# A change to a kernel

A Trainium2 kernel in raw Bass. Each change is traced through the code before it is run; then its result is given, and at the end why.

## The inputs

From the reference program:

~~~python
D_MODEL = 1024
BATCH = 1
SEQ = 1024
DEPTH = 1
DEC_BATCH = 1
DEC_SEQ = 32
PAST_LEN = 512
CHUNK = 64
N_META = 16
D_RG = 1024
N_RG_HEADS = 16
RG_HEAD_DIM = D_RG // N_RG_HEADS
RG_CONV = 4
RG_C = 8.0
D_CV = 1024
CV_CONV = 31
D_MIX = D_RG + D_CV
D_IN = 2 * D_RG + 3 * D_CV
EPS = 1e-6
kernel_name = 'hymba_rglru_conformer_stream_step'
_drawn_inputs = setup_inputs
def setup_inputs(seed: int = 0) -> dict:
    key = jax.random.key(seed)
    ks = jax.random.split(key, 24)
    f32 = jnp.float32
    nrm = lambda k, s, sc: jax.random.normal(k, s, f32) * sc
    u = jax.random.uniform(ks[12], (DEPTH, D_RG), f32, 0.9, 0.999)
    a0 = u ** (1.0 / RG_C)
    lam = jnp.log(a0) - jnp.log1p(-a0)
    return {
        'x_prompt': nrm(ks[0], (BATCH, SEQ, D_MODEL), 1.0),
        'x_sample': nrm(ks[1], (DEC_BATCH, DEC_SEQ, D_MODEL), 1.0),
        'state_rg_h': nrm(ks[2], (DEPTH, DEC_BATCH, D_RG), 0.5),
        'state_rg_conv': nrm(ks[3], (DEPTH, DEC_BATCH, RG_CONV - 1, D_RG), 1.0),
        'state_cv_conv': nrm(ks[4], (DEPTH, DEC_BATCH, CV_CONV - 1, D_CV), 0.5),
        'meta_tokens': nrm(ks[5], (N_META, D_MODEL), 1.0),
        'pre_norm_g': 1.0 + nrm(ks[6], (DEPTH, D_MODEL), 0.02),
        'w_in': nrm(ks[7], (DEPTH, D_MODEL, D_IN), D_MODEL ** -0.5),
        'rg_conv_w': nrm(ks[8], (DEPTH, RG_CONV, D_RG), RG_CONV ** -0.5),
        'rg_conv_b': nrm(ks[9], (DEPTH, D_RG), 0.02),
        'rg_wa': nrm(ks[10], (DEPTH, N_RG_HEADS, RG_HEAD_DIM, RG_HEAD_DIM), RG_HEAD_DIM ** -0.5),
        'rg_ba': nrm(ks[11], (DEPTH, D_RG), 0.02),
        'rg_wx': nrm(ks[13], (DEPTH, N_RG_HEADS, RG_HEAD_DIM, RG_HEAD_DIM), RG_HEAD_DIM ** -0.5),
        'rg_bx': nrm(ks[14], (DEPTH, D_RG), 0.02),
        'rg_lambda': lam,
        'cv_conv_w': nrm(ks[15], (DEPTH, CV_CONV, D_CV), CV_CONV ** -0.5),
        'cv_conv_b': nrm(ks[16], (DEPTH, D_CV), 0.02),
        'cv_ln_g': 1.0 + nrm(ks[17], (DEPTH, D_CV), 0.02),
        'cv_ln_b': nrm(ks[18], (DEPTH, D_CV), 0.02),
        'cv_w_pw2': nrm(ks[19], (DEPTH, D_CV, D_CV), D_CV ** -0.5),
        'cv_b_pw2': nrm(ks[20], (DEPTH, D_CV), 0.02),
        'w_out': nrm(ks[21], (DEPTH, D_MIX, D_MODEL), D_MIX ** -0.5),
        'post_norm_g': 1.0 + nrm(ks[22], (DEPTH, D_MODEL), 0.02),
    }
def setup_inputs(seed=0):
    import zlib
    import numpy as np
    out = dict(_drawn_inputs(seed))
    spreads = {}
    factors = {'rg_ba': 8.0,
     'rg_bx': 8.0,
     'cv_conv_b': 2.737,
     'cv_ln_g': 4.788,
     'cv_ln_b': 5.623,
     'cv_b_pw2': 3.459,
     'post_norm_g': 3.99}
    for name, (base, spread) in spreads.items():
        noise = np.random.default_rng([zlib.crc32(name.encode()), seed]).standard_normal(out[name].shape)
        drawn = base * np.exp(spread * noise) if base else spread * noise
        out[name] = __import__('jax').numpy.asarray(drawn.astype(out[name].dtype))
    for name, factor in factors.items():
        out[name] = (out[name] * factor).astype(out[name].dtype)
    return out
~~~

## The kernel

This version passes the check below. Parts that the changes do not touch are left out, as marked.

~~~python
from contextlib import ExitStack
import numpy as np
import concourse.bass as bass
from concourse import mybir
from concourse.alu_op_type import AluOpType as ALU
F32 = mybir.dt.float32
F32R = mybir.dt.float32r
ACT = mybir.ActivationFunctionType
P = 128
D = 1024
KT = D // P
META, SEQ, DEC = 16, 1024, 32
T = META + SEQ + DEC
TO = SEQ + DEC
EPS = 1e-6
XCH = [(0, 358), (358, 358), (716, 356)]
OCH = 352
assert sum(n for _, n in XCH) == T and 3 * OCH == TO
RW = 4
RPAD = RW - 1
R_SAMPLE_IN = RPAD + META + SEQ + RPAD
R_LEN = 1080
R_CH = R_LEN // 3
# ... lines 24 to 26 left out
CW = 31
CPAD = CW - 1
V_SAMPLE_IN = CPAD + META + SEQ + CPAD
V_IN = V_SAMPLE_IN + DEC
C_LEN = SEQ + CPAD + DEC
C_SAMPLE = SEQ + CPAD
C_CH = C_LEN // 3
# ... lines 34 to 37 left out
Q_CW, Q_BA, Q_BX, Q_SP, Q_NSP = PAR, PAR + CW, PAR + CW + 1, PAR + CW + 2, PAR + CW + 3
PARQ = Q_NSP + 1
O_HP, O_HS, O_RP, O_RS, O_CP, O_CS = 0, 1, 2, 5, 8, 38
NOUT = O_CS + CPAD
# ... lines 42 to 44 left out
ORDER = {s: i for i, s in enumerate(SECTIONS)}
# ... lines 46 to 48 left out
X_BANK = [0, 2, 6]
LAST_GR_BANK = [7, 0, 3]
PW_BANK = [4, 0]
# ... lines 52 to 58 left out
YCH = [(0, 384), (384, 384), (768, 288)]
def build(nc, x_prompt, x_sample, state_rg_h, state_rg_conv, state_cv_conv, meta_tokens, pre_norm_g,
          w_in, rg_conv_w, rg_conv_b, rg_wa, rg_ba, rg_wx, rg_bx, rg_lambda, cv_conv_w, cv_conv_b,
# ... lines 62 to 64 left out
    def take(nbytes):
        at = top[0]
        top[0] = at + (nbytes + 31) // 32 * 32
        assert top[0] <= nc.sbuf_usable_end, (top[0], nc.sbuf_usable_end)
        return at
    def at(name, shape, dt, offset):
        return nc.alloc_sbuf_tensor_at(name, [P] + shape, dt, offset=offset)
    def new(name, shape, dt=F32):
        return at(name, shape, dt, take(4 * int(np.prod(shape))))
    act_hi_at = top[0]
    act_hi = new("act_hi", [KT, T], F32R)
    act_lo = new("act_lo", [KT, T], F32R)
    conv_at = take(4 * KT * C_LEN)
    conv_out = at("conv_out", [KT, C_LEN], F32, conv_at)
    yc_lo = at("yc_lo", [KT, C_LEN], F32R, conv_at)
    wstage_at = take(2 * 4 * D)
    wstage = at("wstage", [2, KT, P], F32, wstage_at)
    w_hi = new("w_hi", [2, KT, P], F32R)
    w_lo = new("w_lo", [2, KT, P], F32R)
    w2_at = take(2 * 4 * D)
    w2_hi = at("w2_hi", [KT, P], F32R, w2_at)
    w2_lo = at("w2_lo", [KT, P], F32R, w2_at + 4 * D)
# ... lines 87 to 90 left out
    WHI = [w_hi[:, 0], w_hi[:, 1], w2_hi[:, :, :]]
    WLO = [w_lo[:, 0], w_lo[:, 1], w2_lo[:, :, :]]
    arena = top[0]
    def phase(start):
        spot = [start]
        def put(name, shape, dt=F32):
            o = spot[0]
            spot[0] = (o + 4 * int(np.prod(shape)) + 31) // 32 * 32
            assert spot[0] <= nc.sbuf_usable_end, (name, spot[0], nc.sbuf_usable_end)
            return at(name, shape, dt, o)
# ... lines 101 to 112 left out
    rg_xl = at("rg_xl", [R_LEN], F32R, arena + 2 * 4 * R_LEN)
# ... lines 114 to 116 left out
    y_rg = put("y_rg", [TO])
    silu_gc = put("silu_gc", [TO])
    gate_w = put("gate_w", [2, KT, 64])
# ... lines 120 to 133 left out
    par_rows = at("par_rows", [D], F32, arena)
    put2, spot2 = phase(cv_bufs)
    sqs = put2("sqs", [4, C_LEN])
    rstd_at = spot2[0]
    rstd_b = put2("rstd_b", [C_LEN])
    silu_l = at("silu_l", [2, TO], F32, cv_bufs)
    state_rows = at("state_rows", [D], F32, rstd_at)
    assert arena + 4 * KT * TO <= cv_bufs
    yr = at("yr", [KT, TO], F32, arena)
    yr_lo = at("yr_lo", [KT, TO], F32R, arena)
    put3, _ = phase(arena + 4 * KT * TO)
    o_tok = put3("o_tok", [9, D])
    rs_o = put3("rs_o", [2, 9])
    put4, spot = phase(w2_at)
# ... lines 148 to 153 stand in the diff
    silu_spill = nc.dram_tensor("silu_spill", [KT, P, TO], F32, kind="Internal").ap()
    yr_spill = nc.dram_tensor("yr_spill", [KT, P, TO], F32, kind="Internal").ap()
    ctx = ExitStack()
    with ctx:
        def sem(name):
            return ctx.enter_context(nc.semaphore(name))
        x_loaded = [sem(f"x_loaded{i}") for i in range(4)]
        g_loaded = sem("g_loaded")
        par_loaded = sem("par_loaded")
        gatew_loaded = sem("gatew_loaded")
        consts = sem("consts")
        x_ss = sem("x_ss")
        x_rt = sem("x_rt")
# ... lines 167 to 179 left out
        w_los = sem("w_los")
# ... lines 181 to 225 left out
        var_done = sem("var_done")
        ln_rstd = sem("ln_rstd")
        z_done = sem("z_done")
        ln_silu = sem("ln_silu")
        v_hi = sem("v_hi")
        v_hi_dve = sem("v_hi_dve")
        v_lo = [sem("v_lo0"), sem("v_lo1")]
        st_turned = sem("st_turned")
        st_rows = sem("st_rows")
        st_out = sem("st_out")
        silu_loaded = [sem("silu_loaded0"), sem("silu_loaded1")]
        pw = sem("pw")
# ... lines 238 to 243 stand in the diff
        o_copied = sem("o_copied")
        o_sq = sem("o_sq")
        o_ssq = sem("o_ssq")
        ss_done = sem("ss_done")
        o_turned = sem("o_turned")
        o_placed = sem("o_placed")
        ss_root = sem("ss_root")
        ss_rs = sem("ss_rs")
        o_scaled = sem("o_scaled")
        y_ready = [sem("y_ready_dve"), sem("y_ready_pool")]
        xr_loaded = [sem(f"xr_loaded{j}") for j in range(3)]
        y_stored = sem("y_stored")
# ... lines 256 to 266 left out
        NX = len(x_tiles)
# ... lines 268 to 273 left out
        par_src = [(P_CW, cv_conv_w[0]), (P_RW, rg_conv_w[0]), (P_RB, rg_conv_b), (P_BA, rg_ba),
# ... lines 275 to 284 left out
        def _(sp):
            def load_x(t):
                for row, src, r0, n in x_tiles[t]:
                    if t >= 4:
                        sp.wait_ge(x_normed, t - 3)
                    sp.dma_start(x_in[row:row + n, t % 4, :], src[r0:r0 + n, :]).then_inc(x_loaded[t % 4], 16)
            def load_w(slot, src):
                sp.dma_start(wstage[:, slot], src).then_inc(w_loaded[slot], 16)
# ... lines 293 to 302 left out
            for t in range(4, NX):
                load_x(t)
            sp.wait_ge(w_los, 1)
            load_w(0, w_in_cols("x", 0))
            sp.wait_ge(w_los, 2)
            load_w(1, w_in_cols("v", 1))
            sp.wait_ge(w_los, 3)
            load_w(0, w_in_cols("g", 1))
            def loop_loads(c, fst, last):
                sp.wait_ge(w_los, c * NS + 4)
                after_reg_wait()
                load_w(0, w_in_cols("gr", c))
                sp.wait_ge(w_los, c * NS + 5)
                after_reg_wait()
                load_w(1, w_in_cols("gc", c))
                sp.wait_ge(w_los, c * NS + 6)
                after_reg_wait()
                load_w(1, w_in_cols("gr", KT - 1) if last else w_in_cols("v", c + 2))
                sp.wait_ge(w_los, c * NS + 7)
                after_reg_wait()
                load_w(0, w_in_cols("x", c + 1))
                sp.wait_ge(w_los, c * NS + 8)
# ... lines 325 to 337 left out
            sp.wait_ge(w_los, N_IN - 1)
            load_w(0, w_pw_v[:, :, 0:P])
            sp.wait_ge(w_los, N_IN)
# ... lines 341 to 353 left out
            with sp.Fori(0, 2) as p:
                for h in range(2):
                    sp.wait_ge(yc, p * 2 + h + 1)
# ... lines 357 to 367 left out
            for h in range(2):
                sp.wait_ge(yc, 4 + h + 1)
# ... lines 370 to 379 left out
            for n in range(2):
                c0, rows = flat[n]
                sp.dma_start(x_res0[0:rows, n], xp_v[c0:c0 + rows, :]).then_inc(xr_loaded[0], 16)
            sp.wait_ge(half_done, KT)
            for n in range(2, 9):
                c0, rows = flat[n]
                src, r0 = (xp_v, c0) if c0 < SEQ else (xs_v, 0)
                sp.dma_start(x_res2[0:rows, n - 2], src[r0:r0 + rows, :]).then_inc(xr_loaded[n // 3], 16)
            for n, (c0, rows) in enumerate(flat):
                dst, r0 = (y_prompt[0], c0) if c0 < SEQ else (y_sample[0], 0)
                if n % 3 < 2:
                    sp.wait_ge(y_ready[0], n // 3 * 2 + n % 3 + 1)
                else:
                    sp.wait_ge(y_ready[1], n // 3 + 1)
                sp.dma_start(dst[r0:r0 + rows, :], o_tok[0:rows, n]).then_inc(y_stored, 16)
            sp.wait_ge(y_stored, 16 * len(flat))
        @block.gpsimd
        def _(pool):
            pool.memset(ident[:, :], 0.0).then_inc(consts, 1)
            pool.memset(mean_w[:, :], 1.0 / D).then_inc(consts, 1)
            pool.memset(eps_col[:, :], EPS).then_inc(consts, 1)
            pool.memset(gate_h[:, :, :].bitcast(F32), 0.0).then_inc(consts, 1)
            pool.memset(gate_l[:, :, :].bitcast(F32), 0.0).then_inc(consts, 1)
# ... lines 403 to 415 stand in the diff
            def w_lo_part(slot, stage, n):
                pool.wait_ge(w_his, n)
                TT(WLO[slot], wstage[:, stage], WHI[slot], ALU.subtract).then_inc(w_los, 1)
            def add_one(d):
                pool.wait_ge(g_read, 2 * d + 2)
                take_wait()
                pool.tensor_scalar(tanh_g[:, :], tanh_g[:, :], 1.0, None, ALU.add).then_inc(one_added, 1)
            def conv_input(d, b):
                pool.wait_ge(v_copied, 3 * d + 3)
                pool.wait_ge(one_added, d + 1)
                for lo, hi, src in ((CPAD, CPAD + META + SEQ, tanh_g[:, 0:META + SEQ]),
                                    (V_SAMPLE_IN, V_IN, tanh_g[:, META + SEQ:T])):
                    TT(cv_in[:, b, lo:hi], src, cv_in[:, b, lo:hi], ALU.mult).then_inc(glu_done, 1)
            def rg_low(c):
# ... lines 430 to 432 left out
                TT(rg_xl[:, :], rg_x[:, :], rg_xh[:, :], ALU.subtract).then_inc(rgxl, 1)
            def y_part(c, gr_reads):
                pool.wait_ge(h_done, 2 * c + 2)
                pool.wait_ge(gr_read, gr_reads)
                TT(y_rg[:, 0:SEQ], rb[:, META:META + SEQ], y_rg[:, 0:SEQ], ALU.mult).then_inc(y_done, 1)
                TT(y_rg[:, SEQ:TO], rb[:, R_SAMPLE:R_SAMPLE + DEC], y_rg[:, SEQ:TO], ALU.mult)\
                    .then_inc(y_done, 1)
            def tile(c, b, fst, second):
# ... lines 441 to 443 left out
                w_lo_part(1, 0, c * NS + 7)
                w_lo_part(2, 0, c * NS + 8)
                rg_low(c)
                if not fst:
                    y_part(c - 1, c)
                w_lo_part(0, 0, c * NS + 9)
                w_lo_part(1, 1, c * NS + 10)
                if not fst:
                    pool.wait_ge(conv_done, c + 1)
                    if second:
                        TT(csum[:, :], conv_out[:, 0, :], conv_out[:, 1, :], ALU.add).then_inc(csummed, 1)
                    else:
                        pool.wait_ge(csummed, c - 1)
# ... lines 457 to 463 stand in the diff
            pool.memset(rg_in[:, 0:RPAD], 0.0).then_inc(pads, 1)
            pool.memset(rg_in[:, R_SAMPLE_IN + DEC:R_IN + 1], 0.0).then_inc(pads, 1)
            pool.memset(cv_in[:, :, 0:CPAD], 0.0).then_inc(pads, 1)
            pool.wait_ge(pads, 3)
            add_one(0)
            w_lo_part(0, 0, 4)
            conv_input(0, 0)
            w_lo_part(1, 1, 5)
            tile(0, 0, True, False)
            tile(1, 1, False, True)
            tile(2, 0, False, False)
            with pool.Fori(1, KT // 2 - 1) as i:
                tile(i * 2 + 1, 1, False, False)
# ... lines 477 to 480 left out
            for i, k in enumerate(LO_POOL):
                hi_done(pool, k)
                TT(act_lo[:, k, 0:SEQ], conv_out[:, k, 0:SEQ], act_hi[:, k, 0:SEQ],
                   ALU.subtract).then_inc(v_lo[0], 1)
                TT(act_lo[:, k, SEQ:TO], conv_out[:, k, C_SAMPLE:C_LEN], act_hi[:, k, SEQ:TO],
                   ALU.subtract).then_inc(v_lo[0], 1)
            y_part(KT - 1, KT - 1 + 3)
            pool.wait_ge(st_rows, 2)
            for dst, row, n in ((rg_h_p[0], O_HP, 1), (rg_h_s[0], O_HS, 1), (rg_c_p[0, 0], O_RP, RPAD),
                                (rg_c_s[0, 0], O_RS, RPAD), (cv_c_p[0, 0], O_CP, CPAD),
                                (cv_c_s[0, 0], O_CS, CPAD)):
                pool.dma_start(dst, state_rows[row:row + n, :]).then_inc(st_out, 16)
            pool.wait_ge(st_out, 16 * 6)
            for j in range(3):
                n, rows = 3 * j + 2, out_tiles[j][2][1]
                pool.wait_ge(xr_loaded[j], 16 * 3)
                pool.wait_ge(o_scaled, j + 1)
                TT(o_tok[0:rows, n], o_tok[0:rows, n], x_res2[0:rows, n - 2], ALU.add).then_inc(y_ready[1], 1)
        @block.tensor
        def _(pe):
            def product(out, wh, wl, xh, xl, start, stop):
# ... lines 502 to 514 stand in the diff
                pe.wait_ge(x_normed, t + 1)
                if t >= 3:
                    pe.wait_ge(x_lo, t - 2)
                for k in range(KT):
                    mm = pe.transpose(ps[:, X_BANK[t % 3] + k // 4, k % 4 * P:k % 4 * P + rows],
                                      x_norm[0:rows, t % 2, k * P:(k + 1) * P], ident[0:rows, 0:rows])
                mm.then_inc(x_turned, 1)
            def gate_chunk(j, banks=(GATE_R_BANK, GATE_I_BANK)):
                for m, bank in enumerate(banks):
                    mm = product(ps[:, bank, 0:R_CH], gate_h[:, m], gate_l[:, m],
                                 rg_xh[:, j * R_CH:(j + 1) * R_CH], rg_xl[:, j * R_CH:(j + 1) * R_CH],
                                 True, True)
                    mm.then_inc(gates, 1)
            def tile(c, fst):
                d = c + 1
                pe.wait_ge(w_los, c * NS + 4)
# ... lines 531 to 534 left out
                for j in range(3):
                    if j == 1 and not fst:
                        pe.wait_ge(gates_read, 6 * c)
                    chunk("g", j)
                pe.wait_ge(w_los, c * NS + 5)
# ... lines 540 to 543 left out
                for j in range(3):
                    chunk("v", j)
                pe.wait_ge(g_read, 2 * d + 2)
                for j in range(3):
                    if j == 2:
                        pe.wait_ge(v_copied, 3 * d + 3)
                    chunk("x", j)
                pe.wait_ge(w_los, c * NS + 6)
                for j in range(3):
                    if j == 2:
                        pe.wait_ge(x_read, 3 * c + 1)
                    chunk("gc", j)
                pe.wait_ge(w_los, c * NS + 7)
                chunk("gr", 0)
                chunk("gr", 1)
                pe.wait_ge(x_read, 3 * c + 3)
                pe.wait_ge(rgxl, c + 1)
                pe.wait_ge(gwl, 2 * c + 2)
                gate_chunk(0)
                chunk("gr", 2)
                pe.wait_ge(gates_read, 6 * c + 2)
                gate_chunk(1)
# ... lines 566 to 577 stand in the diff
                                  par_rows[0:PAR, k * P:(k + 1) * P], ident[0:PAR, 0:PAR])
            mm.then_inc(par_turned, 1)
            pe.wait_ge(w_los, 2)
            for j in range(3):
                chunk("v", j)
            pe.wait_ge(par_ready, 1)
            tile(0, True)
            with pe.Fori(1, KT - 1) as c:
                tile(c, False)
            c = KT - 1
            pe.wait_ge(w_los, c * NS + 3)
            pe.wait_ge(gates_read, 6 * c - 2)
            for j in (1, 2, 0):
                if j == 0:
                    pe.wait_ge(gates_read, 6 * c)
                chunk("x", j)
            pe.wait_ge(w_los, N_IN - 1)
            pe.wait_ge(x_read, 3 * c + 1)
            for j in range(3):
                chunk("gc", j)
            pe.wait_ge(gr_read, c)
            pe.wait_ge(csummed, KT - 1)
            for j in range(3):
                mm = pe.matmul(ps[:, 1 + j, 0:C_CH], mean_w[:, :], csum[:, j * C_CH:(j + 1) * C_CH],
                               start=True, stop=True)
            mm.then_inc(mean_done, 1)
            pe.wait_ge(w_los, N_IN)
            pe.wait_ge(x_read, 3 * c + 3)
            chunk("gr", 0, LAST_GR_BANK[0])
            chunk("gr", 1, LAST_GR_BANK[1])
            pe.wait_ge(gc_read, KT)
            for k in SQ_TILES:
# ... lines 610 to 613 left out
                for j in range(3):
                    mm = pe.matmul(ps[:, 4 + j, 0:C_CH], mean_w[:, :], sqs[:, k % 4, j * C_CH:(j + 1) * C_CH],
                                   start=(k == 0), stop=(k == SQ_TILES[-1]))
                mm.then_inc(sq_used, 1)
            pe.wait_ge(centred, KT)
            chunk("gr", 2, LAST_GR_BANK[2])
# ... lines 620 to 623 left out
            def pw_pair(p, fst):
                for h in range(2):
# ... lines 626 to 630 left out
                    else:
                        pe.wait_ge(yc, p * 2 + h - 1)
                    for k in range(KT):
# ... lines 634 to 638 left out
                        for j in range(3):
                            mm = product(ps[:, PW_BANK[h] + j, 0:OCH], WHI[h][:, k], WLO[h][:, k],
                                         act_hi[:, k, j * OCH:(j + 1) * OCH],
                                         act_lo[:, k, j * OCH:(j + 1) * OCH], k == 0, k == KT - 1)
                    mm.then_inc(pw, 1)
                    if fst:
                        pe.wait_ge(gr_read, KT - 1 + 3)
                        pe.wait_ge(gates_read, 6 * KT - 4 + 2 * h)
                        gate_chunk(1 + h, (7, 3))
            pw_pair(0, True)
            with pe.Fori(1, KT // 2) as p:
                pw_pair(p, False)
            pe.wait_ge(gates_read, 6 * KT)
            pe.wait_ge(cv_saved, 2 * KT)
            pe.wait_ge(rg_saved, 2 * KT)
            pe.wait_ge(h_saved, 2 * KT)
            for k in range(KT):
                mm = pe.transpose(ps[0:NOUT, 3 + 4 * (k // 4), k % 4 * P:(k % 4 + 1) * P],
# ... lines 657 to 667 stand in the diff
                    pe.wait_ge(o_placed, e * 3 + j - 2)
                for i, (c0, rows) in enumerate(out_tiles[j]):
                    mm = pe.transpose(ps[0:rows, 4 + j, i * P:(i + 1) * P],
                                      o_c[:, j % 2, i * P:i * P + rows], ident[:, :])
                mm.then_inc(o_turned, 1)
            def token_sums(j):
                pe.wait_ge(o_ssq, 3 * (KT - 1) + j + 1)
                if j > 0:
                    pe.wait_ge(ss_root, 3 * j)
                for i, (c0, rows) in enumerate(out_tiles[j]):
                    mm = pe.matmul(ps[0:rows, 7, i:i + 1], ssq[:, c0:c0 + rows], mean_w[:, 0:1],
                                   start=(i == 0), stop=True, skip_group_check=True)
                mm.then_inc(ss_done, 1)
            def o_tile(e, first, last):
                for h in range(2):
                    pe.wait_ge(late_los, e * 2 + N_OUT - N_IN + 1 + h)
                    for j in range(3):
                        if h == 0:
                            pe.wait_ge(o_sq, e * 3 - 2 + j)
                        for k in range(KT):
                            mm = o_steps(h, k, j, h == 0 and k == 0, h == 1 and k == KT - 1)
                            if h == 1 and j > 0 and k == 2:
                                turn_out(e, j - 1, False)
                            if h == 1 and j > 0 and k == 3 and last:
                                token_sums(j - 1)
                        if h == 0 and j == 2:
                            mm.then_inc(half_done, 1)
                        if h == 0 and j == 0:
                            turn_out(e - 1, 2, first)
                        if h == 1:
                            mm.then_inc(oproj, 1)
            pe.wait_ge(yc, KT)
            for h in range(2):
                pe.wait_ge(late_los, N_OUT - N_IN + 1 + h)
# ... lines 702 to 708 stand in the diff
                    mm.then_inc(half_done, 1)
# ... lines 710 to 715 stand in the diff
            o_tile(KT - 1, False, True)
            turn_out(KT - 1, 2, False)
            token_sums(2)
        @block.scalar
        def _(act):
            A = act.activation
            def take_wait():
                act.sem_inc(act_steps, 1)
            def w_hi_part(slot, stage):
                A(WHI[slot], wstage[:, stage], ACT.Copy).then_inc(w_his, 1)
            act.preload_act_table(ACT.Sqrt)
            act.wait_ge(consts, 6)
            def x_stats(t):
                rows = x_rows[t]
# ... lines 730 to 732 left out
                A(sq_junk[0:rows, :], x_in[0:rows, t % 4, :], ACT.Square,
                  accum_out=sums[0:rows, t:t + 1]).then_inc(x_ss, 1)
                act.wait_ge(x_ss, t + 1)
                A(sums[0:rows, t:t + 1], sums[0:rows, t:t + 1], ACT.Sqrt, scale=1.0 / D,
                  bias=eps_col[0:rows, :]).then_inc(x_rt, 1)
            def x_hi_part(t):
                rows = x_rows[t]
                b = X_BANK[t % 3]
                act.wait_ge(x_turned, t + 1)
                A(act_hi[:, :, t * P:t * P + rows].rearrange("p (b k) t -> p b k t", b=2),
                  ps[:, b:b + 2, :].rearrange("p b (k t) -> p b k t", t=P)[:, :, :, 0:rows],
                  ACT.Copy).then_inc(x_hi, 1)
            for t in range(NX + 2):
                if t < NX:
# ... lines 747 to 757 left out
            A(par[:, :, 0:PAR].rearrange("p (b k) n -> p b k n", b=2),
              ps[:, 3:8:4, :].rearrange("p b (k n) -> p b k n", n=P)[:, :, :, 0:PAR],
              ACT.Copy).then_inc(par_ready, 1)
# ... lines 761 to 771 left out
            def cv_setup(d, b, reuse):
# ... lines 773 to 776 left out
                A(par_cv[:, b:b + 1, :], par[:, bass.ds(d, 1), :], ACT.Copy).then_inc(par_cv_set, 1)
                A(cv_in[:, b:b + 1, CPAD + META + SEQ:V_SAMPLE_IN],
                  par[:, bass.ds(d, 1), P_CS:P_CS + CPAD], ACT.Copy, scale=2.0).then_inc(cv_state_set, 1)
            def copy_v(d, b):
                act.wait_ge(proj, 6 if isinstance(d, int) and d == 0 else d * (3 * NS) - 3)
                A(cv_in[:, b, CPAD:CPAD + 716].rearrange("p (j n) -> p j n", j=2), ps[:, 0:2, 0:358],
                  ACT.Copy).then_inc(v_copied, 1)
                A(cv_in[:, b, CPAD + 716:CPAD + META + SEQ], ps[:, 2, 0:324], ACT.Copy).then_inc(v_copied, 1)
                A(cv_in[:, b, V_SAMPLE_IN:V_IN], ps[:, 2, 324:356], ACT.Copy).then_inc(v_copied, 1)
            def rg_setup(c, b, fst, reuse):
# ... lines 787 to 789 left out
                A(par_rg[:, b:b + 1, :], par[:, bass.ds(c, 1), :], ACT.Copy).then_inc(par_rg_set, 1)
# ... lines 791 to 793 left out
                for i in range(2):
                    r = slice(64 * i, 64 * i + 64)
                    act.wait_ge(gatew_loaded, 64)
                    A(gate_h[r, :, 64 * i:64 * i + 64], gate_w[r, :, bass.ds(c, 1), :], ACT.Copy)\
# ... lines 798 to 801 left out
                A(rg_in[:, RPAD + META + SEQ:R_SAMPLE_IN], par_rg[:, b, P_RS:P_RS + RPAD], ACT.Copy)\
# ... lines 803 to 806 left out
            def rg_input(c, b, n, fst):
                act.wait_ge(proj, n + (3 if isinstance(c, int) and c == KT - 1 else 2))
                A(rg_in[:, RPAD:RPAD + 716].rearrange("p (j n) -> p j n", j=2), ps[:, 6:8, 0:358],
                  ACT.Copy).then_inc(x_read, 1)
                act.wait_ge(proj, n + 3)
                A(rg_in[:, RPAD + 716:RPAD + META + SEQ], ps[:, 0, 0:324], ACT.Copy).then_inc(x_read, 1)
                A(rg_in[:, R_SAMPLE_IN:R_SAMPLE_IN + DEC], ps[:, 0, 324:356], ACT.Copy).then_inc(x_read, 1)
# ... lines 814 to 819 left out
            def rg_high(c):
                act.wait_ge(rtaps, 3 * c + 3)
                A(rg_xh[:, :], rg_x[:, :], ACT.Copy).then_inc(rgxh, 1)
# ... lines 823 to 828 left out
            def gates_chunk(c, b, j, banks=(GATE_R_BANK, GATE_I_BANK)):
                cols = slice(j * R_CH, (j + 1) * R_CH)
                for m, (bank, dst, bias) in enumerate(zip(banks, (ra, rd), (Q_BA, Q_BX))):
                    act.wait_ge(gates, 6 * c + 2 * j + m + 1)
                    A(dst[:, cols], ps[:, bank, 0:R_CH], ACT.Tanh, scale=0.5,
# ... lines 834 to 906 left out
            for k in range(KT):
# ... lines 908 to 910 left out
                A(sqs[:, k % 4, :], conv_out[:, k, :], ACT.Square).then_inc(squared, 1)
# ... lines 912 to 919 left out
            for step, k in (("silu", 0), ("silu", 1), ("hi", 0), ("silu", 2), ("hi", 1), ("silu", 3),
                            ("hi", 2), ("silu", 4), ("silu", 5), ("hi", 4), ("silu", 6), ("hi", 5),
                            ("silu", 7), ("hi", 7)):
                if step == "silu":
                    act.wait_ge(z_done, k + 1)
                    A(conv_out[:, k, :], conv_out[:, k, :], ACT.Silu, scale=par[:, k, P_LG:P_LG + 1],
                      bias=par[:, k, P_LB:P_LB + 1]).then_inc(ln_silu, 1)
                else:
                    act.wait_ge(ln_silu, k + 1)
                    act.wait_ge(proj, 3 * N_IN)
                    A(act_hi[:, k, 0:SEQ], conv_out[:, k, 0:SEQ], ACT.Copy).then_inc(v_hi, 1)
                    A(act_hi[:, k, SEQ:TO], conv_out[:, k, C_SAMPLE:C_LEN], ACT.Copy).then_inc(v_hi, 1)
# ... lines 932 to 940 left out
                for h in range(2):
                    act.wait_ge(pw, p * 2 + h + 1)
                    act.wait_ge(w_loaded[h], p * 16 + 16 * ((3 if h == 0 else 2) * KT + 2))
                    w_hi_part(h, h)
                    if isinstance(p, int):
                        gates_chunk(c, 1, 1 + h, (7, 3))
                if isinstance(p, int):
                    decay(c, 1, False)
                    root(c)
            pw_weights(0)
            with act.Fori(1, KT // 2) as p:
                pw_weights(p)
            act.wait_ge(st_turned, 1)
# ... lines 954 to 963 stand in the diff
            def o_chunk(e, j, fst, tokens=0):
                c0, n = YCH[j]
                act.wait_ge(oproj, e * 3 + j + 1)
                act.wait_ge(par_ready, 1)
                A(o_t[:, bass.ds(e, 1), c0:c0 + n], ps[:, j, 0:n], ACT.Copy,
                  scale=par[:, bass.ds(e, 1), P_PG:P_PG + 1].rearrange("p a n -> p (a n)"))\
                    .then_inc(o_copied, 1)
                if not (fst and j == 0):
                    act.wait_ge(o_ssq, e * 3 + j)
                if tokens:
                    act.wait_ge(ss_root, tokens)
                A(ps[:, 3, 0:n], ps[:, j, 0:n], ACT.Square).then_inc(o_sq, 1)
            n_loads = [3 * KT + 1 + KT // 2, 2 * KT + 1 + KT // 2]
            def o_chunk(e, j, fst):
                c0, n = YCH[j]
# ... lines 979 to 982 left out
                A(o_c[:, j % 2:j % 2 + 1, 0:n], ps[:, j:j + 1, 0:n], ACT.Copy,
# ... lines 984 to 1006 left out
            def roots(j):
                act.wait_ge(ss_done, j + 1)
                for i, (c0, rows) in enumerate(out_tiles[j]):
                    n = 3 * j + i
                    A(rs_o[0:rows, 0, n:n + 1], ps[0:rows, 7, i:i + 1], ACT.Sqrt,
                      bias=eps_col[0:rows, :]).then_inc(ss_root, 1)
            def scaled(j):
                n, rows = 3 * j + 2, out_tiles[j][2][1]
                act.wait_ge(o_placed, 3 * e + j + 1)
                act.wait_ge(ss_rs, n + 1)
                A(o_tok[0:rows, n], o_tok[0:rows, n], ACT.Copy, scale=rs_o[0:rows, 1, n:n + 1])\
# ... lines 1018 to 1028 left out
        def _(dve):
            STT, TT, TS = dve.scalar_tensor_tensor, dve.tensor_tensor, dve.tensor_scalar
            def w_lo_part(slot, stage, hi_count):
                dve.wait_ge(w_his, hi_count)
                TT(WLO[slot], wstage[:, stage], WHI[slot], ALU.subtract).then_inc(late_los, 1)
            def x_norm_part(t):
                rows = x_rows[t]
                dve.wait_ge(x_rt, t + 1)
                dve.reciprocal(sums[0:rows, t:t + 1], sums[0:rows, t:t + 1]).then_inc(x_rs, 1)
# ... lines 1038 to 1042 left out
                STT(out=x_norm[0:rows, t % 2, :], in0=x_in[0:rows, t % 4, :], scalar=sums[0:rows, t:t + 1],
                    in1=g_bcast[0:rows, :], op0=ALU.mult, op1=ALU.mult).then_inc(x_normed, 1)
            def x_lo_part(t):
                rows = x_rows[t]
                b = X_BANK[t % 3]
                dve.wait_ge(x_hi, t + 1)
                src = ps[:, b:b + 2, :].rearrange("p b (k t) -> p (b k) t", t=P)[:, :, 0:rows]
                TT(act_lo[:, :, t * P:t * P + rows], src, act_hi[:, :, t * P:t * P + rows],
                   ALU.subtract).then_inc(x_lo, 1)
            for t in range(NX + 2):
                if t < NX:
# ... lines 1054 to 1066 left out
            TT(z, lam, neg, ALU.max).then_inc(der, 1)
# ... lines 1068 to 1071 left out
            chain(TT(s, s2, z, ALU.mult))
            chain(TT(s2, s, s, ALU.mult))
# ... lines 1074 to 1079 left out
            chain(TT(poly, poly, neg, ALU.add))
            chain(TS(par[:, :, Q_SP], poly, 8.0, None, ALU.mult))
            TS(par[:, :, Q_NSP], poly, -8.0, None, ALU.mult).then_inc(der, 1)
            TS(par[:, :, Q_CW:Q_CW + CW], par[:, :, P_CW:P_CW + CW], 0.5, None, ALU.mult).then_inc(der, 1)
# ... lines 1084 to 1087 left out
            def tap(d, b, k):
                src, w = cv_in[:, b, META + k:META + k + C_LEN], par_cv[:, b, Q_CW + k:Q_CW + k + 1]
                if k > 0:
                    dve.wait_ge(taps, d * CPAD + k)
                if k == 0:
                    TS(acc[:, :], src, w, par_cv[:, b, P_CB:P_CB + 1], ALU.mult, ALU.add).then_inc(taps, 1)
                elif k < CPAD:
                    STT(out=acc[:, :], in0=src, scalar=w, in1=acc[:, :], op0=ALU.mult,
                        op1=ALU.add).then_inc(taps, 1)
                else:
                    STT(out=conv_out[:, bass.ds(d, 1), :].rearrange("p a n -> p (a n)"), in0=src, scalar=w,
                        in1=acc[:, :], op0=ALU.mult, op1=ALU.add).then_inc(conv_done, 1)
            def some_taps(d, b, first, end):
                for k in range(first, end):
                    tap(d, b, k)
            def conv_start(d, b, fst):
# ... lines 1104 to 1108 left out
                some_taps(d, b, 0, 2)
# ... lines 1110 to 1112 left out
                tap(d, b, 2)
            def gate_low(c):
                for i in range(2):
                    r = slice(64 * i, 64 * i + 64)
                    dve.wait_ge(gwh, 2 * c + i + 1)
                    TT(gate_l[r, :, 64 * i:64 * i + 64],
                       gate_w[r, :, bass.ds(c, 1), :].rearrange("p m a j -> p m (a j)"),
                       gate_h[r, :, 64 * i:64 * i + 64], ALU.subtract).then_inc(gwl, 1)
            def rtap(c, b, k):
                if k == 1:
                    dve.wait_ge(rtap0, c + 1)
                else:
                    dve.wait_ge(rtaps, 3 * c + k - 1)
                STT(out=rg_x[:, :], in0=rg_in[:, k:k + R_LEN], scalar=par_rg[:, b, P_RW + k:P_RW + k + 1],
                    in1=rg_x[:, :], op0=ALU.mult, op1=ALU.add).then_inc(rtaps, 1)
            def b_part(c):
                dve.wait_ge(root_done, c + 1)
                TT(rc[:, :], rc[:, :], rd[:, :], ALU.mult).then_inc(b_done, 1)
            def scan(c, b):
                dve.wait_ge(b_done, c + 1)
                dve.tensor_tensor_scan(rb[:, 0:META + SEQ], ra[:, 0:META + SEQ], rc[:, 0:META + SEQ], 0.0,
                                       ALU.mult, ALU.add).then_inc(h_done, 1)
                dve.tensor_tensor_scan(rb[:, R_SAMPLE:R_SAMPLE + DEC], ra[:, R_SAMPLE:R_SAMPLE + DEC],
                                       rc[:, R_SAMPLE:R_SAMPLE + DEC], par_rg[:, b, P_H0:P_H0 + 1],
                                       ALU.mult, ALU.add).then_inc(h_done, 1)
# ... lines 1138 to 1146 left out
                                    rg_in[:, i:i + RPAD].rearrange("p (a n) -> p a n", a=1)).then_inc(rg_saved, 1)
            def ix_part(c):
                dve.wait_ge(gates_read, 6 * c + 6)
                STT(out=rd[:, :], in0=rd[:, :], scalar=1.0, in1=rg_x[:, :], op0=ALU.add,
                    op1=ALU.mult).then_inc(ix_done, 1)
            def q_part(c):
                dve.wait_ge(a2_done, c + 1)
                dve.wait_ge(ix_done, c + 1)
                STT(out=rc[:, :], in0=rc[:, :], scalar=1.0, in1=rb[:, :], op0=ALU.add,
                    op1=ALU.mult).then_inc(q_done, 1)
            def tile(c, b, fst, at):
                d, o = c + 1, 1 - b
                conv_start(d, o, False)
# ... lines 1160 to 1174 stand in the diff
                    if k == 28:
# ... lines 1176 to 1186 stand in the diff
            with dve.Fori(1, KT // 2 - 1) as i:
                tile(i * 2 + 1, 1, False, 8)
                tile(i * 2 + 2, 0, False, 8)
            c = KT - 1
            dve.wait_ge(cv_saved, 2 * KT)
            dve.wait_ge(conv_done, KT)
            dve.wait_ge(csummed, KT - 2)
            TT(csum[:, :], csum[:, :], conv_out[:, c, :], ALU.add).then_inc(csummed, 1)
            gate_low(c)
            for k in range(1, RW):
                rtap(c, 1, k)
            save_rg(c)
            dve.wait_ge(mean_done, 1)
            for k in range(KT):
                t = conv_out[:, k, :].rearrange("p (j n) -> p j n", j=3)
                TT(t, t, ps[:, 1:4, 0:C_CH], ALU.subtract).then_inc(centred, 1)
            for k in (4, 6):
                dve.wait_ge(squared, k + 2)
                TT(sqs[:, k % 4, :], sqs[:, k % 4, :], sqs[:, k % 4 + 1, :], ALU.add).then_inc(sq_paired, 1)
            w_lo_part(0, 0, N_PW + 1)
            b_part(c - 1)
            scan(c - 1, 0)
            save_h(c - 1)
            dve.wait_ge(ln_rstd, 2)
            for step, k in (("z", 0), ("z", 1), ("z", 2), ("z", 3), ("lo", 0), ("z", 4), ("z", 5),
                            ("lo", 2), ("hi", 3), ("lo", 3), ("z", 6), ("z", 7), ("hi", 6), ("lo", 5),
                            ("lo", 7)):
                if step == "z":
                    TT(conv_out[:, k, :], conv_out[:, k, :], rstd_b[:, :], ALU.mult).then_inc(z_done, 1)
                elif step == "hi":
                    dve.wait_ge(ln_silu, k + 1)
                    dve.wait_ge(proj, 3 * N_IN)
                    dve.tensor_copy(act_hi[:, k, 0:SEQ], conv_out[:, k, 0:SEQ]).then_inc(v_hi_dve, 1)
                    dve.tensor_copy(act_hi[:, k, SEQ:TO], conv_out[:, k, C_SAMPLE:C_LEN]).then_inc(v_hi_dve, 1)
                else:
                    hi_done(dve, k)
                    TT(act_lo[:, k, 0:SEQ], conv_out[:, k, 0:SEQ], act_hi[:, k, 0:SEQ],
                       ALU.subtract).then_inc(v_lo[1], 1)
                    TT(act_lo[:, k, SEQ:TO], conv_out[:, k, C_SAMPLE:C_LEN], act_hi[:, k, SEQ:TO],
                       ALU.subtract).then_inc(v_lo[1], 1)
            w_lo_part(1, 1, N_PW + 2)
            def pw_out(p):
                for h in range(2):
                    k = p * 2 + h
                    dve.wait_ge(pw, k + 1)
                    dve.wait_ge(silu_loaded[h], p * 16 + 16)
                    STT(out=conv_out[:, bass.ds(k, 1), 0:TO].rearrange("p a (j n) -> p (a j) n", j=3),
                        in0=ps[:, PW_BANK[h]:PW_BANK[h] + 3, 0:OCH], scalar=par[:, bass.ds(k, 1), P_B2:P_B2 + 1].rearrange("p a n -> p (a n)"),
                        in1=silu_l[:, h].rearrange("p (j n) -> p j n", j=3), op0=ALU.add,
                        op1=ALU.mult).then_inc(yc, 1)
                    w_lo_part(h, h, p * 2 + N_PW + 3 + h)
            pw_out(0)
            ix_part(c)
            q_part(c)
            b_part(c)
            scan(c, 1)
            save_h(c)
            with dve.Fori(1, KT // 2) as p:
# ... lines 1245 to 1251 stand in the diff
            def place(e, j):
                dve.wait_ge(o_turned, e * 3 + j + 1)
                n = len(out_tiles[j])
                if j == 2:
                    n -= 1
                    dve.tensor_copy(o_tok[0:DEC, 8:9, bass.ds(e * P, P)],
                                    ps[0:DEC, 6:7, n * P:(n + 1) * P])
                dve.tensor_copy(o_tok[:, 3 * j:3 * j + n, bass.ds(e * P, P)],
                                ps[:, 4 + j, 0:n * P].rearrange("p (a n) -> p a n", n=P)).then_inc(o_placed, 1)
            def add_squares(e, j, fst):
                c0, n = YCH[j]
                dve.wait_ge(o_sq, e * 3 + j + 1)
                if fst:
                    dve.tensor_copy(ssq[:, c0:c0 + n], ps[:, 3, 0:n]).then_inc(o_ssq, 1)
                else:
                    dve.wait_ge(o_ssq, e * 3 + j - 2)
                    TT(ssq[:, c0:c0 + n], ssq[:, c0:c0 + n], ps[:, 3, 0:n], ALU.add).then_inc(o_ssq, 1)
# ... lines 1269 to 1285 left out
            def rstd(j):
                for i, (c0, rows) in enumerate(out_tiles[j]):
                    n = 3 * j + i
                    dve.wait_ge(ss_root, n + 1)
                    dve.reciprocal(rs_o[0:rows, 1, n:n + 1], rs_o[0:rows, 0, n:n + 1]).then_inc(ss_rs, 1)
# ... lines 1291 to 1313 left out
_INS = ["x_prompt", "x_sample", "state_rg_h", "state_rg_conv", "state_cv_conv", "meta_tokens", "pre_norm_g",
        "w_in", "rg_conv_w", "rg_conv_b", "rg_wa", "rg_ba", "rg_wx", "rg_bx", "rg_lambda", "cv_conv_w",
# ... lines 1316 to 1318 left out
def kernel(**inputs):
# ... lines 1320 to 1323 left out
    for name in _INS:
        a = np.ascontiguousarray(inputs[name])
        arrays[f"in_{name}"] = a
        args.append(nc.dram_tensor(f"in_{name}", a.shape, mybir.dt.from_np(a.dtype), kind="ExternalInput").ap())
    for i, shape in enumerate(_OUTS):
        args.append(nc.dram_tensor(f"out_{i}", shape, F32, kind="ExternalOutput").ap())
# ... lines 1330 to 1332 left out
~~~

## The check

Each version is built for the chip and then run in the instruction-level simulator with its race detector on. The run must end, and the outputs must be finite and agree with the reference within bounds. A version can fail by a data race, a semaphore race, a deadlock, NaN or inf, wrong values, a read of memory that it has not written, or a refusal by the build. The simulator fills memory that was never written with NaN and refuses most reads of bytes that still belong to an earlier tile.

## Change 1, to the kernel above

~~~diff
--- before.py
+++ after.py
@@ -148,6 +148,8 @@
     o_c = put4("o_c", [2, YCH[0][1]])
     ssq = put4("ssq", [TO])
     assert spot[0] <= w2_at + 2 * 4 * D
+    y0_hi = at("y0_hi", [TO], F32R, w2_at)
+    y0_f = at("y0_f", [TO], F32, w2_at)
     x_res0 = at("x_res0", [2, D], F32, wstage_at)
     x_res2 = at("x_res2", [7, D], F32, act_hi_at)
     ps = nc.alloc_psum_tensor("ps", [P, 8, 512], F32)
@@ -238,6 +240,7 @@
         yc = sem("yc")
         yr_in = sem("yr_in")
         yh = sem("yh")
+        y0_placed = sem("y0_placed")
         yl = sem("yl")
         oproj = sem("oproj")
         half_done = sem("half_done")
@@ -403,13 +406,6 @@
             pool.wait_ge(consts, 5)
             pool.affine_select(out=ident[:, :], in_=ident[:, :], compare_op=ALU.not_equal, fill=1.0,
                                base=0, pattern=[[-1, P]], channel_multiplier=1).then_inc(consts, 1)
-            for row, src in par_src:
-                n = src.shape[0]
-                pool.dma_start(par_rows[row:row + n, :], src).then_inc(par_loaded, 16)
-            for m, w in enumerate((rg_wa, rg_wx)):
-                for b in range(2):
-                    pool.dma_start(gate_w[64 * b:64 * b + 64, m],
-                                   w[0].rearrange("(c b) i j -> b i c j", b=2)[b]).then_inc(gatew_loaded, 16)
             TT = pool.tensor_tensor
             def take_wait():
                 pool.sem_inc(pool_steps, 1)
@@ -457,7 +453,16 @@
                         take_wait()
                         TT(csum[:, :].rearrange("p (a n) -> p a n", a=1), csum[:, :].rearrange("p (a n) -> p a n", a=1),
                            conv_out[:, bass.ds(c, 1), :], ALU.add).then_inc(csummed, 1)
+            def load_par(rows):
+                for row, src in rows:
+                    pool.dma_start(par_rows[row:row + src.shape[0], :], src).then_inc(par_loaded, 16)
+            load_par(par_src[:7])
             w_lo_part(0, 0, 1)
+            load_par(par_src[7:])
+            for m, w in enumerate((rg_wa, rg_wx)):
+                for b in range(2):
+                    pool.dma_start(gate_w[64 * b:64 * b + 64, m],
+                                   w[0].rearrange("(c b) i j -> b i c j", b=2)[b]).then_inc(gatew_loaded, 16)
             w_lo_part(1, 1, 2)
             w_lo_part(2, 0, 3)
             pool.wait_ge(par_turned, 1)
@@ -502,13 +507,15 @@
                 pe.matmul(out, wh, xh, start=start, stop=False)
                 pe.matmul(out, wh, xl, start=False, stop=False)
                 return pe.matmul(out, wl, xh, start=False, stop=stop)
-            def chunk(s, j, bank=None):
+            def chunk(s, j, bank=None, between={}):
                 bank = (BANK[s] + j) % 8 if bank is None else bank
                 c0, n = (META + j * OCH, OCH) if s in ("gr", "gc") else XCH[j]
                 w = WSLOT[s]
                 for k in range(KT):
                     mm = product(ps[:, bank, 0:n], WHI[w][:, k], WLO[w][:, k],
                                  act_hi[:, k, c0:c0 + n], act_lo[:, k, c0:c0 + n], k == 0, k == KT - 1)
+                    if k in between:
+                        turn_x(between[k])
                 mm.then_inc(proj, 1)
             def turn_x(t):
                 rows = x_rows[t]
@@ -566,12 +573,12 @@
                 pe.wait_ge(gc_read, c + 1)
                 gate_chunk(2, (5, 6))
             pe.wait_ge(consts, 6)
-            for j, (t0, t1) in enumerate(((0, 5), (5, 8), (8, NX))):
-                for t in range(t0, t1):
-                    turn_x(t)
-                pe.wait_ge(w_los, 1)
+            for t in range(5):
+                turn_x(t)
+            pe.wait_ge(w_los, 1)
+            for j, between in enumerate(({1: 5, 3: 6, 6: 7}, {2: 8}, {})):
                 pe.wait_ge(x_lo, 3 * j + 3)
-                chunk("g", j)
+                chunk("g", j, between=between)
             pe.wait_ge(par_loaded, 16 * len(par_src))
             for k in range(KT):
                 mm = pe.transpose(ps[:, 3 + 4 * (k // 4), k % 4 * P:k % 4 * P + PAR],
@@ -657,11 +664,12 @@
                                   states[:, k, :], ident[:, :])
             mm.then_inc(st_turned, 1)
             halves = [(act_hi, yc_lo), (act_lo, yr_lo)]
-            def o_steps(h, k, j, start, stop):
+            def o_steps(h, k, j, start, stop, aside=False):
                 hi, lo = halves[h]
                 c0, n = YCH[j]
                 return product(ps[:, j, 0:n], WHI[h][:, k], WLO[h][:, k],
-                               hi[:, k, c0:c0 + n], lo[:, k, c0:c0 + n], start, stop)
+                               y0_hi[:, c0:c0 + n] if aside else hi[:, k, c0:c0 + n],
+                               lo[:, k, c0:c0 + n], start, stop)
             def turn_out(e, j, fst):
                 pe.wait_ge(o_copied, e * 3 + j + 1)
                 if not fst:
@@ -702,7 +710,8 @@
                 for k in range(KT):
                     pe.wait_ge(yl, h * KT + k + 1)
                     for j in range(3):
-                        mm = o_steps(h, k, j, h == 0 and k == 0, h == 1 and k == KT - 1)
+                        mm = o_steps(h, k, j, h == 0 and k == 0, h == 1 and k == KT - 1,
+                                     aside=(h == 0 and k == 0))
                         if h == 1 and k == KT - 1:
                             mm.then_inc(oproj, 1)
                 if h == 0:
@@ -710,6 +719,7 @@
             pe.wait_ge(st_rows, 2)
             for j in range(2):
                 turn_out(0, j, True)
+            pe.wait_ge(y0_placed, 1)
             o_tile(1, True, False)
             with pe.Fori(2, KT - 1) as e:
                 o_tile(e, False, False)
@@ -954,10 +964,14 @@
             for i in range(2):
                 A(state_rows[0:NOUT, i * 512:(i + 1) * 512], ps[0:NOUT, 3 + 4 * i, :], ACT.Copy)\
                     .then_inc(st_rows, 1)
+            act.wait_ge(yc, 1)
+            A(y0_hi[:, :], conv_out[:, 0, 0:TO], ACT.Copy).then_inc(yh, 1)
             act.wait_ge(pw, KT)
-            for k in range(KT):
+            for k in range(1, KT):
                 act.wait_ge(yc, k + 1)
                 A(act_hi[:, k, 0:TO], conv_out[:, k, 0:TO], ACT.Copy).then_inc(yh, 1)
+            act.wait_ge(yh, 1)
+            A(act_hi[:, 0, 0:TO], y0_f[:, :], ACT.Copy).then_inc(y0_placed, 1)
             act.wait_ge(yr_in, 16)
             for k in range(KT):
                 A(act_lo[:, k, 0:TO], yr[:, k, :], ACT.Copy).then_inc(yh, 1)
@@ -1160,15 +1174,16 @@
                 gate_low(c)
                 tap(d, o, 3)
                 for k in range(4, CW):
+                    if not fst and k == at + 1:
+                        b_part(c - 1)
+                    if not fst and k == at + 2:
+                        scan(c - 1, 1 - b)
                     if not fst and k == at + 3:
-                        b_part(c - 1)
-                    if not fst and k == at + 4:
-                        scan(c - 1, 1 - b)
-                    if not fst and k == at + 5:
                         save_h(c - 1)
-                    if not fst and at <= k < at + 3:
-                        rtap(c, b, k - at + 1)
-                    if k == at + 3:
+                    if k == at:
+                        if not fst:
+                            for r in range(1, RW):
+                                rtap(c, b, r)
                         save_rg(c)
                     if k == 26:
                         ix_part(c)
@@ -1176,11 +1191,10 @@
                         q_part(c)
                     tap(d, o, k)
             conv_start(0, 0, True)
-            some_taps(0, 0, 3, 22)
+            some_taps(0, 0, 3, 23)
             for k in range(1, RW):
                 rtap(0, 0, k)
-                tap(0, 0, 21 + k)
-            some_taps(0, 0, 25, CW)
+            some_taps(0, 0, 23, CW)
             tile(0, 0, True, 4)
             tile(1, 1, False, 4)
             tile(2, 0, False, 6)
@@ -1245,7 +1259,8 @@
                 pw_out(p)
             for k in range(KT):
                 dve.wait_ge(yh, k + 1)
-                TT(yc_lo[:, k, 0:TO], conv_out[:, k, 0:TO], act_hi[:, k, 0:TO], ALU.subtract).then_inc(yl, 1)
+                TT(yc_lo[:, k, 0:TO], conv_out[:, k, 0:TO], y0_hi[:, :] if k == 0 else act_hi[:, k, 0:TO],
+                   ALU.subtract).then_inc(yl, 1)
             for k in range(KT):
                 dve.wait_ge(yh, KT + k + 1)
                 TT(yr_lo[:, k, :], yr[:, k, :], act_lo[:, k, 0:TO], ALU.subtract).then_inc(yl, 1)
~~~

### Trace

1. The hunks in order.
- H1: new names `y0_hi` (F32R) and `y0_f` (F32), [TO], both at `w2_at`.
- H2: new semaphore `y0_placed`.
- H3: the `par_rows` and `gate_w` DMAs leave the head of the Pool stream (`par_loaded`, `gatew_loaded`).
- H4: they return around `w_lo_part(0, 0, 1)`: seven before it, the rest after.
- H5: `chunk` gains `between`, which calls `turn_x` after step k.
- H6: `turn_x` 5, 6, 7 move into chunk g0 and `turn_x(8)` into g1; banks `X_BANK`, `BANK["g"]`; `x_lo`, `x_turned`, `proj`.
- H7: `o_steps(aside=)` reads `y0_hi` in place of `hi[:, k]`.
- H8: the first output tile uses `aside` at h=0, k=0.
- H9: PE waits on `y0_placed` before `o_tile(1, ...)`.
- H10: ACT writes `y0_hi` after `yc >= 1`, before `pw >= KT`; later copies `y0_f` into `act_hi[:, 0]`.
- H11: DVE `tile` regroups `rtap`, `save_rg`, `b_part`, `scan`, `save_h`.
- H12: the three `rtap(0, 0, k)` run together after tap 22.
- H13: `yc_lo[:, 0]` subtracts `y0_hi`.

2. H1, bytes. `y0_hi` takes 4·1056 = 4224 B from `w2_at`. It covers all of `w2_hi` (0..4096) and 128 B of `w2_lo`. `o_c` is [2, 384]: slot 0 at 0..1536, slot 1 at 1536..3072. `ssq` is 3072..7296. So `y0_hi` aliases weight slot 2, both `o_c` slots and `ssq` columns 0..287. It fits inside the 8192 B taken.

3. H10, first write of `y0_hi`. Is slot 2 still read? The printed pointwise and output matmuls use `WHI[h]`, h in 0, 1. The matmuls read slot 2 only through `WSLOT` in `chunk`. The write follows `act.wait_ge(st_turned, 1)`; `st_turned` comes from a PE transpose issued after every chunk, and the Trainium skill, "PSUM — Partial Sum Buffer", states that matmuls complete in program order. Pool's writes of `WLO[2]` precede the `w_los` waits of those chunks. `conv_out[:, 0]` is covered by `yc >= 1`. The write is ordered behind all old users.

4. H10, `yh` counts. Before: 8 increments for `act_hi`, 8 for `act_lo`. After: 1 (`y0_hi`) + 7 + 8 = 16, all from ACT in the same order. DVE's `wait_ge(yh, k + 1)` maps to k=0→`y0_hi`, k=7→`act_hi[:, 7]`; the second loop still needs 9..16. The `y0_f` copy increments `y0_placed`, not `yh`, so the constants hold.

5. The copy `A(act_hi[:, 0, 0:TO], y0_f, Copy)`. It reads bytes ACT wrote as `y0_hi`; `act.wait_ge(yh, 1)` orders that same-engine read. It is raw Bass with fixed offsets, so the second name is the same bytes, written before the read. It overwrites `act_hi[:, 0]`, last read by the pointwise matmuls; `act.wait_ge(pw, KT)` precedes it. The first output tile no longer reads `act_hi[:, 0]` (aside), and DVE k=0 reads `y0_hi`. `o_tile(1)` reads it behind `pe.wait_ge(y0_placed, 1)`, one increment against one wait. The bytes copied are the already rounded high part, the same value that `yc_lo[:, 0]` was formed against.

6. Can `o_c` or `ssq` overwrite `y0_hi` while it is read? Readers: DVE (k=0), PE (h=0, k=0), ACT (`y0_f` copy).
- First `o_c` write: ACT `o_chunk`; its waits at lines 979 to 982 are left out. It reads `ps[:, j]`, and the printed earlier definition waits on `oproj >= e*3+j+1`.
- `oproj` 1 comes from PE at h=1, k=7, after `pe.wait_ge(yl, 16)`. PE's aside matmuls complete earlier in order. DVE's k=0 read gave `yl` 1.
- The `y0_f` read: `yl` 9 needs `yh >= 9`, which is the `act_lo[:, 0]` copy, issued on ACT after the `y0_f` copy. ACT's queue is strict FIFO. The chain `y0_f` copy → `yh` 9..16 → `yl` 16 → `oproj` → `o_sq` → `ssq` write stands between that read and both overwrites.
The chain rests on ACT's increments following queue order, as every counted `yh` wait does, and eight full copies lie between.

7. H8, PE read of `y0_hi`. `pe.wait_ge(yl, 1)` follows DVE's `wait_ge(yh, 1)`, so the ACT write has completed. Operand is SBUF F32R, slices 0:384, 384:768, 768:1056, legal like `act_hi`. No cycle at H9: ACT reaches the `y0_f` copy on `yc`, `pw`, `yh`, none of which needs `o_tile(1)`.

8. H6, deadlock. `turn_x(t)` needs `x_normed >= t+1` and `x_lo >= t-2`. Inside g0 (entered at `x_lo >= 3`): t=5 needs 3, t=6 needs 4, t=7 needs 5; these need `x_turned` 3..5, issued before. g1 needs `x_lo >= 6` (turn 5, done); t=8 needs 6. g2 needs 9, from turn 8 inside g1. Columns: g0 0..358 lies in tiles 0..2, g1 to 716 in tiles up to 5, g2 to 1072 in tile 8. PE now waits on `w_los >= 1` before turn 5, as it did after turn 4 before. No wait points forward.

9. H6, banks. Do the transposes hit the open accumulation bank? Turns use banks 0,1 / 2,3 / 6,7. `BANK` is left out. In the old order g0 ran after turns 0..4 and before 5..7 with no `g_read` wait, so its result survived turns into 6,7 (t=5), 0,1 (t=6), 2,3 (t=7) and its bank is 4 or 5. g1 is the next bank and survived t=8 in 6,7 with ACT reading 2,3: g0=4, g1=5. g2=6 follows `x_lo >= 9`. The Trainium skill, "PSUM — Partial Sum Buffer", says a first write clears bits only in its own bank, so groups in 4 and 5 are untouched. `mm.then_inc(proj, 1)` still names the product's last matmul, since `turn_x` has its own `mm`.

10. H3, H4. No waits were in the removed block. Totals are unchanged: `16 * len(par_src)` for PE, 64 for ACT. The later DMAs sit behind `w_his >= 1`, which ACT gives in lines left out; the printed `par_ready` and `gatew_loaded` waits come after the x phase, and PE needs `w_los >= 1` before its `par_loaded` wait in both versions. Both waits ask for the full sum, so partial counts cannot meet them. Here issuing the later ones only adds a wait in front of them, and nothing relied on the earlier issue.

11. H11, `rtap`. Each waits: k=1 on `rtap0 >= c+1`, k=2 on `rtaps >= 3c+1`, k=3 on `3c+2`; back-to-back updates of `rg_x` are ordered. `save_rg(c)` follows them directly, the pattern of the last tile; it reads `rg_in`, covered through `rtap0` or its own left-out waits. For c=0 it moves from k=7 to k=4, after H12's `rtap` calls.

12. H11, order against `b_part(c-1)`. Old, at=4: rtap at 4, 5, 6; `b_part` at 7, `scan` 8, `save_h` 9. New: rtaps at 4, `b_part` 5, `scan` 6, `save_h` 7. The relative order of these is kept; only plain taps move between them. `scan` waits on `b_done`, one tap still separates each pair, and `b_part` waits on `root_done >= c`. Taps wait only on `taps`, so no other engine needs a tap that is now delayed except through `conv_done`, which was behind these waits already.

13. H12. Taps 3..22 then 23..30; old 3..21, 22..24, 25..30. Each tap runs once, and `taps` counts are the same.

14. Weighing. No certain fault shows in the printed lines. The riskiest new access is the read of `y0_f` against the later `o_c` and `ssq` writes on the same bytes; `pe.wait_ge(yl, h * KT + k + 1)` with DVE's `wait_ge(yh, KT + k + 1)` closes it. The bank map and the `o_chunk` waits are inferred only. The forecast is a pass.

Verdict before the run: it passes the check (chance of passing: 77 in 100).

### Result

The version read memory that it had not written, or went out of bounds.

~~~text
RuntimeError: Attempt to read data for sbuf tensor y0_f_101 (id: 58) accessed memory that's potentially conflicting with
  - y0_hi_100 (line 71, 
~~~

## Trying a fix

The message says that a read of tensor `y0_f_101` (id 58) touched memory potentially conflicting with `y0_hi_100`, allocated at line 71; the rest is cut. `A(y0_hi[:, :], conv_out[:, 0, 0:TO], ACT.Copy)` writes 4·1056 = 4224 bytes per partition at `w2_at` under the name `y0_hi`. Nothing writes `y0_f`; `A(act_hi[:, 0, 0:TO], y0_f[:, :], ACT.Copy)` reads those bytes through it. The bytes belong to the tensor last written there, and `act.wait_ge(yh, 1)` orders time without changing that owner. Step 5 took equal offsets as enough. The repair must read through `y0_hi` and keep the F32 view. A `bitcast(F32)` does both, as the `gate_h` memset does for a write. The other printed new readers, PE and DVE, already name `y0_hi`, so only this read needs mending and `y0_f` can go.

~~~diff
--- before.py
+++ after.py
@@ -150,5 +150,4 @@
     assert spot[0] <= w2_at + 2 * 4 * D
     y0_hi = at("y0_hi", [TO], F32R, w2_at)
-    y0_f = at("y0_f", [TO], F32, w2_at)
     x_res0 = at("x_res0", [2, D], F32, wstage_at)
     x_res2 = at("x_res2", [7, D], F32, act_hi_at)
@@ -972,5 +971,5 @@
                 A(act_hi[:, k, 0:TO], conv_out[:, k, 0:TO], ACT.Copy).then_inc(yh, 1)
             act.wait_ge(yh, 1)
-            A(act_hi[:, 0, 0:TO], y0_f[:, :], ACT.Copy).then_inc(y0_placed, 1)
+            A(act_hi[:, 0, 0:TO], y0_hi[:, :].bitcast(F32), ACT.Copy).then_inc(y0_placed, 1)
             act.wait_ge(yr_in, 16)
             for k in range(KT):
~~~

The copy now reads the tensor that ACT wrote, at the same offset, so the ownership conflict ends. The F32 view keeps the rounded high part unchanged, and no count or space total moves. The remaining risk is a fault that the stop hid: the race detector has not yet judged the later `o_c` and `ssq` writes over these bytes. Their order rests on later ACT increments and on `oproj`, which appears sufficient, so a pass is likely. Chance of passing: 86 in 100.

The patched version passed the check.

The run confirms that the stop came from the tensor name alone. No further fault appeared behind it, such as one at the later `o_c` and `ssq` writes. The patch quiets the check while the program does the same as before: address, F32 read, data and waits are unchanged. It gives up nothing but a second name. The patched version was not run on a chip, and the regrouped taps and moved DMAs were never tested alone.

## Why change 1 failed

The simulator refuses most reads of bytes that still belong to an earlier tile, as the check's description states, and it goes by the tensor through which they were last written. Before the change there was no `y0_hi` and no second name for it: the first output tile read its high part from `act_hi[:, 0]`, under the name it was written.

By the code, only the checker objects: both names are fixed at one offset, and `act.wait_ge(yh, 1)` orders the read behind the write, so a chip would read the intended bytes (not run on a chip).

The trace in hindsight. Step 5 went wrong: "It is raw Bass with fixed offsets, so the second name is the same bytes, written before the read." That holds for addresses, but it left out the rule of the check that most reads, this one among them, must go through the tensor that last wrote the bytes. A search of the diff for writers of `y0_f` would have shown only its declaration and one read.

Step 6 traced, and step 14 ranked, the ordering of that read against later `o_c` and `ssq` writes as the main risk; the patched version keeps that order and passed, so the race detector found no fault there. The waits of the `o_chunk` in use, lines 979 to 982, are left out, so the printed code alone does not show that order in full. The byte counts in step 2 recount correctly. Step 12 was wrong that only plain taps move: `save_rg(c)` came after `b_part(c - 1)` and now comes before it, an order the patched version keeps. Step 14's "No certain fault shows in the printed lines" and its pass forecast fell with step 5.

To carry over. When a change declares a second SBUF tensor at an offset already in use, check that every read under either name touches only bytes last written under that same name. A second tensor that serves only as a dtype view is never written itself, so the simulator refused the read through it, while `.bitcast` on the written tensor passed here.
